# A change to a kernel

A Trainium2 kernel in raw Bass. Each change is traced through the code before it is run; then its result is given, and at the end why.

## The inputs

From the reference program:

~~~python
D_MODEL = 1024
BATCH = 1
SEQ = 256
DEPTH = 2
N_HEADS = 16
N_KV_GROUPS = 2
HEADS_PER_GROUP = N_HEADS // N_KV_GROUPS
HEAD_DIM = 64
N_KV_PARTS = 6
N_BRANCH = 3
L_CMP = 32
STRIDE_CMP = 16
L_SLC = 64
N_SEL = 16
WINDOW = 512
Q_CHUNK = 64
CONV_WIDTH = 31
FFN_HIDDEN = -(-(8 * D_MODEL) // (3 * 256)) * 256
EPS = 1e-6
NEG = -1e30
FORCE = 1e9
DEPTH_2 = 1
N_MEM = 256
D_MIX = D_MODEL
ML_HEADS = 4
ML_DH = D_MIX // 2 // ML_HEADS
ML_W = ML_HEADS * ML_DH
ML_CHUNK = 64
CONV_W = 4
FX_HEADS = 8
FX_DH = (D_MIX - ML_W) // FX_HEADS
FX_W = FX_HEADS * FX_DH
Q_BLOCK = 128
X_HEADS = 4
X_DH = D_MODEL // X_HEADS
D_FF = 4 * D_MODEL
IN_SIZES = (2 * ML_W, ML_W, ML_W, ML_HEADS, ML_HEADS, FX_W, FX_W, FX_W, FX_HEADS)
IN_COLS = 4 * ML_W + 2 * ML_HEADS + 3 * FX_W + FX_HEADS
_drawn_inputs = setup_inputs
def setup_inputs(seed=0):
    out = dict(first_inputs(seed))
    for name, value in second_inputs(seed + 1).items():
        if name != "x":
            out[name + "_2"] = value
    return out
def setup_inputs(seed=0):
    import zlib
    import numpy as np
    out = dict(_drawn_inputs(seed))
    spreads = {}
    factors = {'a_ln_b': 3.12,
     'cmp_pos_k': 8.0,
     'b_norm': 4.921,
     'ml_conv_b_2': 8.0,
     'ml_b_i_2': 64.0,
     'ml_b_f_2': 34.936,
     'fx_b_f_2': 26.168,
     'ln_x_2': 5.077,
     'ln_mem_2': 3.583}
    for name, (base, spread) in spreads.items():
        noise = np.random.default_rng([zlib.crc32(name.encode()), seed]).standard_normal(out[name].shape)
        drawn = base * np.exp(spread * noise) if base else spread * noise
        out[name] = __import__('jax').numpy.asarray(drawn.astype(out[name].dtype))
    for name, factor in factors.items():
        out[name] = (out[name] * factor).astype(out[name].dtype)
    return out
~~~

## The kernel

This version passes the check below. Parts that the changes do not touch are left out, as marked.

~~~python
from contextlib import ExitStack
import concourse.bass as bass
from concourse import mybir
F32 = mybir.dt.float32
F32R = mybir.dt.float32r
ACT = mybir.ActivationFunctionType
ALU = mybir.AluOpType
AX = mybir.AxisListType
P = 128
S, D = 256, 1024
TT = S // P
KT = D // P
EPS = 1e-6
NEG = -1e30
TAPS, TAPS2 = 31, 4
# ... lines 16 to 18 left out
HEADS, GROUPS, DH = 16, 2, 64
NCMP = 15
MLH, MLD = 4, 128
FXH = 8
XH = 4
# ... lines 24 to 30 stand in the diff
VECS = [("a_norm", 8), ("a_pw1_b", 16), ("a_dw_b", 8), ("a_ln_g", 8), ("a_ln_b", 8),
        ("kv_norm", 8), ("b_norm", 8), ("ffn_norm", 16), ("final_norm", 8), ("ln1_2", 8),
        ("ml_conv_b_2", 8), ("ln_x_2", 8), ("ln_mem_2", 8), ("ln2_2", 8)]
CONV, FFN0, NSA, FFN1, MID, IN2, MEM, CROSS, FF, LAST = range(10)
def build_kernel(nc, a, out):
    col, n = {}, 0
    for name, rows in VECS:
        col[name] = n
# ... lines 39 to 41 left out
    with ctx:
        def sb(name, shape, dt=F32):
            return ctx.enter_context(nc.sbuf_tensor(name, shape, dt))
        def halves(name, shape):
            return sb(name + "_hi", shape, F32R), sb(name + "_lo", shape, F32R)
        def sem(name):
            return ctx.enter_context(nc.semaphore(name))
        raw = [sb(f"raw{i}", [P, SLOT]) for i in range(RAWS)]
# ... lines 50 to 52 left out
        xn = halves("xn", [P, KT, S])
        ffa = halves("ffa", [P, 4, S])
        act = sb("act", [P, 7184])
        actf = act[:, :]
        PAD = TAPS - 1
# ... lines 58 to 64 left out
        ident = sb("ident", [P, P])
        ones = sb("ones", [P, P])
        mean_w = sb("mean_w", [P, P])
        vecT = sb("vecT", [P, P])
        tapT = sb("tapT", [P, KT, TAPS + TAPS2])
# ... lines 70 to 80 left out
        ptf = pt[:, :, :].rearrange("p a b -> p (a b)")
# ... lines 82 to 98 left out
        bank = [ctx.enter_context(nc.psum_tensor(f"bank{i}", [P, 512], F32)) for i in range(8)]
        def weights_of(i):
            return pt[:, i % 4, :] if i % 4 < 2 else scaled[:, i % 4 - 2, :]
        def scores_of(i):
            return soft[:, i % 4, :] if i % 4 < 3 else gain_row[:, 0:800]
        vecs = ptf[:, 0:P]
# ... lines 105 to 115 stand in the diff
        k2 = vf[:, 0:1024].rearrange("p (g b k) -> p g b k", g=GROUPS, b=2)
        vtok = vf[:, 1024:1536].rearrange("p (t b c) -> p t b c", t=TT, b=2)
        memk = actf[:, 0:2048].rearrange("p (f m) -> p f m", m=S)
        memv = actf[:, 2048:4096].rearrange("p (t c) -> p t c", t=TT)
        MLV = MLD + 1
        mlv = actf[:, 4096:4096 + TT * MLH * MLV].rearrange("p (t h c) -> p t h c", t=TT, c=MLV)
        mlo = actf[:, 5136:6160].rearrange("p (t c) -> p t c", t=TT)
        fxv = actf[:, 6160:7184].rearrange("p (t c) -> p t c", t=TT)
        row = scaled[0:FXH, :, :].rearrange("p a b -> p (a b)").rearrange("p (r t) -> p r t", t=S)
        memraw = actf[:, 0:2048].rearrange("p (t n) -> p t n", t=TT)
# ... lines 126 to 128 left out
        NSA_PIECES = [slice(256, 271), slice(0, 128), slice(128, 256),
                      slice(272, 287), slice(288, 544), slice(544, 800)]
        raw_loaded = [sem(f"raw_loaded{i}") for i in range(RAWS)]
# ... lines 132 to 139 left out
        small_loaded = sem("small_loaded")
        mem_loaded = sem("mem_loaded")
        gains_loaded = sem("gains_loaded")
        last_gain_loaded = sem("last_gain_loaded")
        xn_hi = sem("xn_hi")
# ... lines 145 to 150 stand in the diff
        o_hi = sem("o_hi")
        gates_copied = sem("gates_copied")
        out_stored = sem("out_stored")
        pool_step = sem("pool_step")
        consts_built = sem("consts_built")
# ... lines 156 to 162 left out
        xn_ready = sem("xn_ready")
        acc_done = sem("acc_done")
        out_ready = sem("out_ready")
        pre_turned = sem("pre_turned")
        pre_copied = sem("pre_copied")
# ... lines 168 to 175 stand in the diff
        squared = sem("squared")
        squares_summed = sem("squares_summed")
        halved = sem("halved")
        std_ready = sem("std_ready")
        normed = sem("normed")
# ... lines 181 to 307 left out
        def splitter(emit):
            at = [0]
# ... lines 310 to 329 left out
        def h_count(k, t):
            return TT * h_order.index(k) + t + 1
# ... lines 332 to 335 left out
        def tok(t):
            return slice(P * t, P * t + P)
        block = ctx.enter_context(nc.Block())
        vec_loads, tap_loads = [], []
        for name, rows in VECS:
            s = a[name]
            vec_loads.append((vecs[col[name]:col[name] + rows, :],
                              s.rearrange("(k p) -> k p", p=P) if len(s.shape) == 1 else
                              s.rearrange("a (k p) -> (a k) p", p=P)))
        tap_loads.append((taps[0:TAPS, :], a["a_dw_w"][0]))
        tap_loads.append((taps[TAPS:TAPS + TAPS2, :], a["ml_conv_w_2"][0]))
        for b, name in enumerate(("cmp_pos_k", "cmp_pos_v")):
            for g in range(2):
                tap_loads.append((pos[:, P * b + DH * g:P * b + DH * g + DH], a[name]))
        pool_loads, act_loads, sp_loads = vec_loads[0:3], vec_loads[3:9], vec_loads[9:]
        @block.sync
        def _(sp):
# ... lines 353 to 358 stand in the diff
                    if is_split[last]:
# ... lines 360 to 365 stand in the diff
                    for dst, src in sp_loads:
                        sp.dma_start(dst, src).then_inc(vecs_loaded_sp, 16)
                    for dst, src in tap_loads:
                        sp.dma_start(dst, src).then_inc(taps_loaded, 16)
            for t in range(TT):
                sp.wait_ge(out_ready, t + 1)
                sp.dma_start(out[0].rearrange("(t p) n -> p t n", p=P)[:, t, :],
                             scaled[:, t, :]).then_inc(out_stored, 16)
            sp.wait_ge(out_stored, 32)
        @block.gpsimd
        def _(pool):
            nc.gpsimd.memset(ident[:, :], 0.0).then_inc(pool_step, 1)
# ... lines 378 to 380 left out
            nc.gpsimd.affine_select(out=ident[:, :], in_=ident[:, :], compare_op=ALU.not_equal, fill=1.0,
                                    base=0, pattern=[[-1, P]], channel_multiplier=1).then_inc(consts_built, 1)
            for dst, src in pool_loads:
                pool.dma_start(dst, src).then_inc(vecs_loaded_pool, 16)
            def root(k):
                for t in range(TT):
                    c = TT * k + t
                    pool.wait_ge(ss_ready, c + 1)
                    nc.gpsimd.tensor_scalar(msq[:, c:c + 1], ssq[:, c:c + 1], EPS, None,
                                            ALU.add).then_inc(ms_ready, 1)
# ... lines 391 to 406 left out
            def mask(m, pattern, base, step):
                nc.gpsimd.affine_select(out=m, in_=m, compare_op=ALU.is_ge, fill=NEG, base=base,
                                        pattern=pattern, channel_multiplier=step).then_inc(consts_built, 1)
# ... lines 410 to 420 left out
            for i in range(HEADS):
                slope = 2.0 ** (-8.0 * (i + 1) / HEADS)
                nc.gpsimd.tensor_scalar(biases[:, i, 0:3 * P], dist8[:, :], slope, None, ALU.mult)
                nc.gpsimd.tensor_scalar(biases[:, i, 3 * P:3 * P + 32],
                                        dist8c[:, :, :].rearrange("p a b -> p (a b)"), slope, None,
                                        ALU.mult).then_inc(bias_built, 1)
            pool.wait_ge(h_ready, h_count(NSA, 0))
            nc.gpsimd.memset(ptf[:, 0:2 * 32 * 2 * NCMP], 0.0).then_inc(window_zero, 1)
# ... lines 429 to 431 left out
            nc.gpsimd.tensor_scalar(den[:, 4, :], den[:, 3, :], 1.0 / MLD, EPS, ALU.mult,
                                    ALU.add).then_inc(ml_ms, 1)
# ... lines 434 to 438 left out
        def _(sc):
            for dst, src in act_loads:
                sc.dma_start(dst, src).then_inc(vecs_loaded, 16)
            def split(c, m):
                sc.wait_ge(raw_loaded[c % RAWS], loads_through(c))
# ... lines 444 to 446 left out
                nc.scalar.activation(split_slot[m % SPLITS][0][:, 0:n], raw[c % RAWS][:, 0:n],
                                     ACT.Copy).then_inc(split_hi, 1)
            through = splitter(split)
            def squares(k, src, ready, together=False):
                idx = turning.index(k) if k in turning else None
                def diagonal(t):
# ... lines 453 to 455 left out
                    nc.scalar.activation(root_diag[:, t, :], ident[:, :], ACT.Copy,
                                         scale=rstd[:, TT * k + t:TT * k + t + 1]).then_inc(root_diag_ready, 1)
                for t in range(TT):
                    ready(t)
                    nc.scalar.activation(scaled[:, t, :], src[:, t, :], ACT.Square, scale=D ** -0.5,
# ... lines 461 to 469 left out
            def take_hi(k, which=0):
                name, off = gains[k][which]
                for n in range(4):
                    if which == 0:
                        sc.wait_ge(turned, 4 * turning.index(k) + n + 1)
                    for kt in (2 * n, 2 * n + 1):
                        g = col[name] + off + kt
                        x = nc.scalar.activation(xn[0][:, kt, :], bank[n][:, S * (kt % 2):S * (kt % 2) + S], ACT.Copy,
                                                 scale=vecT[:, g:g + 1])
                    x.then_inc(xn_hi, 1)
                if k in stage_before and which == 0:
                    through(last_before(k) + 3)
            sc.wait_ge(consts_built, 1)
            squares(CONV, h, lambda t: sc.wait_ge(x_loaded[t], 16), together=True)
# ... lines 484 to 497 stand in the diff
                if ft >= 4:
                    sc.wait_ge(glu_done, ft - 3)
# ... lines 500 to 509 stand in the diff
            sc.dma_start(pw2_row, a["a_pw2_b"]).then_inc(small_loaded, 16)
            sc.wait_ge(pads_zero, 1)
# ... lines 512 to 528 stand in the diff
                                     ACT.Square).then_inc(squared, 1)
            sc.wait_ge(stat_done, 2)
            nc.scalar.activation(softf[:, 0:S], bank[1][:, 0:S], ACT.Sqrt, bias=eps_col[:, :]).then_inc(std_ready, 1)
            for ft in range(KT):
                sc.wait_ge(normed, ft // 2 + 1)
                nc.scalar.activation(v[:, ft, :], v[:, ft, :], ACT.Silu,
                                     bias=vecT[:, col["a_ln_b"] + ft:col["a_ln_b"] + ft + 1],
                                     scale=vecT[:, col["a_ln_g"] + ft:col["a_ln_g"] + ft + 1]
                                     ).then_inc(silu_ready, 1)
            def ffn_act(which):
                stage = f"ffn{which}"
                for ft in range(FT):
                    through(chunk_of[stage + "_in"][ft] + 2)
                    n, b = UP0[stage] + ft, slice(S * (ft % 4), S * (ft % 4) + S)
                    sc.wait_ge(up_done, n + 1)
                    nc.scalar.activation(softf[:, b], bank[ft % 4][:, 0:S], ACT.Silu).then_inc(gate_act, 1)
                    sc.wait_ge(glu_done, n + 1)
                    if ft >= 4:
                        sc.wait_ge(*freed[chunk_of[stage + "_out"][ft // 2 - 2]])
                    nc.scalar.activation(ffa[0][:, ft % 4, :], ptf[:, b], ACT.Copy).then_inc(ffa_hi, 1)
# ... lines 549 to 553 left out
            def nsa_exp(i):
                s = scores_of(i)
                sc.wait_ge(shifted, i + 1)
                for n, piece in enumerate(NSA_PIECES):
                    x = nc.scalar.activation(s[:, piece], s[:, piece], ACT.Exp, scale=-1.0,
                                             bias=nmax[:, i % 2, n:n + 1], accum_out=rsum[:, i % 2, n:n + 1])
# ... lines 560 to 563 left out
            for half in range(2):
                nc.scalar.activation(k2[DH * half:DH * half + DH, 1, :, :].rearrange("p b k -> p (b k)"),
                                     bank[5][DH:P, :], ACT.Copy).then_inc(kv_act, 1)
# ... lines 567 to 573 left out
            for b in range(4):
# ... lines 575 to 578 left out
                nc.scalar.activation(qTf[:, 512 * b:512 * b + 512], bank[Q_BANK[b]][:, :],
                                     ACT.Copy).then_inc(q_ready, 1)
                if b == 0:
# ... lines 582 to 584 left out
                    nc.scalar.activation(vcmp[:, :], bank[7][0:NCMP, P:2 * P], ACT.Copy).then_inc(kv_act, 1)
            def nsa_evac(i):
# ... lines 587 to 591 left out
                nc.scalar.activation(dst[0:NCMP, 768 + P:1024], bank[5][0:NCMP, 384:512],
                                     ACT.Copy).then_inc(pt_act, 1)
            def out_hi(pv, dst, src):
                sc.wait_ge(pv_done, pv)
                nc.scalar.activation(dst, src, ACT.Copy).then_inc(o_hi, 1)
# ... lines 597 to 609 left out
            sc.dma_start(gain_row[:, :], a["final_norm"].rearrange("(a n) -> a n", a=1)
                         .broadcast_to([P, D])).then_inc(gains_loaded, 16)
# ... lines 612 to 616 left out
            sc.dma_start(gain_row[:, :], a["ln_f_2"].rearrange("(a n) -> a n", a=1)
                         .broadcast_to([P, D])).then_inc(last_gain_loaded, 16)
# ... lines 619 to 621 left out
            for b in range(4):
                through(chunk_of["ml_qk"][b] + 2)
                sc.wait_ge(in2_done, b + 1)
                nc.scalar.activation(u[:, 2 * b:2 * b + 2, PAD:PAD + S],
                                     bank[b][:, :].rearrange("p (f t) -> p f t", f=2),
                                     ACT.Copy).then_inc(in2_act, 1)
# ... lines 628 to 635 left out
            for b in range(4):
                through(chunk_of["fx_q"][0] + b + 2)
                sc.wait_ge(in2_done, 7 + b)
                nc.scalar.activation(qTf[:, 512 * b:512 * b + 512], bank[b][:, :], ACT.Copy).then_inc(in2_act, 1)
# ... lines 640 to 646 left out
            def memory_evac(b):
# ... lines 648 to 650 left out
                nc.scalar.activation(dst, bank[XKV_BANK[b]][:, :], ACT.Copy).then_inc(xkv_act, 1)
# ... lines 652 to 657 left out
            def mlstm_exp(i):
# ... lines 659 to 661 left out
                nc.scalar.activation(w[:, S:3 * P], w[:, S:3 * P], ACT.Exp,
                                     bias=rcol[:, 1, i:i + 1]).then_inc(ml_exp, 1)
# ... lines 664 to 672 left out
            def fx_exp(i):
# ... lines 674 to 677 left out
                nc.scalar.activation(s[:, P:3 * P], s[:, P:3 * P], ACT.Exp, scale=-1.0,
                                     bias=nmax[:, i % 2, 1:2],
                                     accum_out=rsum[:, i % 2, 1:2]).then_inc(exp_done, 1)
            def fx_evac(i):
# ... lines 682 to 687 left out
                nc.scalar.activation(pt[:, i % 2, 0:3 * P], bank[6 + i % 2][:, 0:3 * P],
                                     ACT.Copy).then_inc(pt_act, 1)
# ... lines 690 to 701 left out
            for t in range(TT):
                sc.wait_ge(ml_turned, t + 1)
                nc.scalar.activation(xn[0][:, 0:MLH, tok(t)], bank[4 + t][:, :].rearrange("p (h c) -> p h c", h=MLH),
                                     ACT.Copy).then_inc(o_hi, 1)
# ... lines 706 to 715 left out
            for b in range(4):
# ... lines 717 to 721 left out
                nc.scalar.activation(qTf[:, 512 * b:512 * b + 512], bank[b][:, :], ACT.Copy).then_inc(q_ready, 1)
            def x_evac(i):
# ... lines 724 to 727 left out
                nc.scalar.activation(pt[:, i % 2, 0:512], bank[6 + i % 2][:, :], ACT.Copy).then_inc(pt_act, 1)
# ... lines 729 to 739 left out
            for g in range(D_FF // S):
# ... lines 741 to 745 left out
                sc.wait_ge(glu_done, n + 1)
                if g >= 2:
                    sc.wait_ge(*freed[chunk_of["ff_out"][g - 2]])
                nc.scalar.activation(ffa[0][:, 2 * (g % 2):2 * (g % 2) + 2, :].rearrange("p f t -> p (f t)"),
                                     ptf[:, 512 * (g % 4):512 * (g % 4) + 512], ACT.Copy).then_inc(ffa_hi, 1)
            h_squares(LAST)
        @block.vector
        def _(ve):
            links = [0]
            def link(x):
                links[0] += 1
                x.then_inc(dve_link, 1)
                ve.wait_ge(dve_link, links[0])
            def less_hi(dst, src, hi):
                return nc.vector.tensor_tensor(dst, src, hi.bitcast(F32), ALU.subtract)
            def split(c, m):
                ve.wait_ge(split_hi, m + 1)
                n, (hi, lo) = used_cols[c], split_slot[m % SPLITS]
                less_hi(lo[:, 0:n], raw[c % RAWS][:, 0:n], hi[:, 0:n]).then_inc(split_lo, 1)
            through = splitter(split)
            def take(k, which=0):
                name, off = gains[k][which]
                for n in range(4):
                    ve.wait_ge(xn_hi, xn_before[k] + 4 * which + n + 1)
                    for kt in (2 * n, 2 * n + 1):
                        g = col[name] + off + kt
                        x = nc.vector.scalar_tensor_tensor(
                            out=xn[1][:, kt, :], in0=bank[n][:, S * (kt % 2):S * (kt % 2) + S],
                            scalar=vecT[:, g:g + 1], in1=xn[0][:, kt, :].bitcast(F32),
                            op0=ALU.mult, op1=ALU.subtract)
                    x.then_inc(xn_ready, 1)
            def add(k):
                last = last_before(k)
                through(last + 1)
                for n, (t, c) in enumerate(ends(k)):
                    if t and c == (0 if k in (NSA, MID, LAST) else 1):
                        through(last + 2)
                    ve.wait_ge(acc_done, 4 * residuals.index(k) + n + 1)
                    part = h[:, t, 512 * c:512 * c + 512]
                    x = nc.vector.tensor_tensor(part, part, bank[4 + 2 * t + c][:, :], ALU.add)
                    if c == 1:
# ... lines 787 to 792 stand in the diff
            through(0)
            take(CONV)
            def glu_pw1(ft):
                through(chunk_of["pw1"][ft] + 2)
                ve.wait_ge(gate_act, ft + 1)
                b = col["a_pw1_b"] + ft
                nc.vector.scalar_tensor_tensor(
                    out=u[:, ft, PAD:PAD + S], in0=bank[ft % 4][:, 0:S], scalar=vecT[:, b:b + 1],
                    in1=softf[:, S * (ft % 4):S * (ft % 4) + S], op0=ALU.add, op1=ALU.mult).then_inc(glu_done, 1)
            glu_pw1(0)
            ve.wait_ge(pre_turned, 2)
            nc.vector.tensor_copy(tapT[:, :, :].rearrange("p k c -> p (k c)"),
                                  bank[5][:, 0:KT * (TAPS + TAPS2)]).then_inc(pre_copied, 1)
            ve.wait_ge(pre_turned, 3)
# ... lines 807 to 842 stand in the diff
            for j in range(2):
                part = v[:, 4 * j:4 * j + 4, :]
                nc.vector.tensor_tensor(part, part, bank[0][:, 0:S].unsqueeze(1).broadcast_to([P, 4, S]),
                                        ALU.subtract).then_inc(centred, 1)
            for j in range(2):
                ve.wait_ge(squared, j + 1)
                x = nc.vector.tensor_tensor(actf[:, D * j:D * j + 512], actf[:, D * j:D * j + 512],
                                            actf[:, D * j + 512:D * j + D], ALU.add)
# ... lines 851 to 853 left out
            link(x)
            link(nc.vector.tensor_tensor(actf[:, 0:512], actf[:, 0:512], actf[:, D:D + 512], ALU.add))
            nc.vector.tensor_tensor(actf[:, 0:S], actf[:, 0:S], actf[:, S:2 * S], ALU.add).then_inc(squares_summed, 1)
            ve.wait_ge(std_ready, 1)
            link(nc.vector.reciprocal(softf[:, S:2 * S], softf[:, 0:S]))
            def normalise(g):
                part = v[:, 2 * g:2 * g + 2, :]
                nc.vector.tensor_tensor(part, part, softf[:, S:2 * S].unsqueeze(1).broadcast_to([P, 2, S]),
                                        ALU.mult).then_inc(normed, 1)
            def silu_halves(g):
                ve.wait_ge(silu_ready, 2 * g + 2)
                part = (slice(None), slice(2 * g, 2 * g + 2))
# ... lines 866 to 878 left out
            def glu(which):
                stage = f"ffn{which}"
                for ft in range(FT):
# ... lines 882 to 884 left out
                    nc.vector.tensor_tensor(ptf[:, b], bank[ft % 4][:, S:2 * S], softf[:, b],
                                            ALU.mult).then_inc(glu_done, 1)
                    ve.wait_ge(ffa_hi, FT * which + ft + 1)
                    less_hi(ffa[1][:, ft % 4, :], ptf[:, b], ffa[0][:, ft % 4, :]).then_inc(ffa_ready, 1)
# ... lines 889 to 893 left out
            for b in range(2):
                kv = bank[4][:, S * b:S * b + S].rearrange("p (n l) -> p l n", l=16)
                for part in range(2):
                    ls = slice(16 * part, 16 * part + 16)
                    for g in range(GROUPS):
                        half = slice(DH * g, DH * g + DH)
                        nc.vector.tensor_tensor(window[half, b, ls, g, :], kv[half, :, part:part + NCMP],
                                                posT[half, b, ls].unsqueeze(2).broadcast_to([DH, 16, NCMP]),
                                                ALU.add).then_inc(window_ready, 1)
# ... lines 903 to 917 left out
            def nsa_shift(i):
# ... lines 919 to 922 left out
                for n, piece in enumerate(NSA_PIECES):
                    t, branch = n // 3, n % 3
                    if branch == 0:
                        src, bias = bank[i % 2][:, piece], biases[:, i, 3 * P + 16 * t:3 * P + 16 * t + NCMP]
                    elif t == 0:
                        src, bias = bank[i % 2][:, piece], biases[:, i, 0:P]
                    else:
                        src, bias = bank[2 + i % 2][:, S * (branch - 1):S * branch], biases[:, i, P:3 * P]
                    x = nc.vector.tensor_tensor_reduce(out=scores_of(i)[:, piece], in0=src, in1=bias,
                                                       scale=-DH ** -0.5, scalar=3e38, op0=ALU.add, op1=ALU.min,
# ... lines 933 to 937 left out
            def nsa_coef(i):
                ve.wait_ge(inverse_ready, i + 1)
                nc.vector.tensor_tensor(coef[:, i % 2, :].rearrange("p (t n) -> p t n", t=TT),
                                        rcol[:, 0, 0:6].rearrange("p (t n) -> p t n", t=TT),
                                        gate_of[:, :, :, i], ALU.mult).then_inc(coef_ready, 1)
# ... lines 943 to 983 left out
            for t in range(TT):
                ve.wait_ge(rstd_ready, TT * MID + t + 1)
                nc.vector.scalar_tensor_tensor(out=h[:, t, :], in0=h[:, t, :],
                                               scalar=rstd[:, TT * MID + t:TT * MID + t + 1], in1=gain_row[:, :],
                                               op0=ALU.mult, op1=ALU.mult).then_inc(h_ready, 1)
# ... lines 989 to 991 left out
            for group in range(2):
                through(chunk_of["ml_qk"][2 * group + 1] + 2)
                ve.wait_ge(in2_act, 2 * group + 2)
                for j in range(TAPS2):
                    for f in range(4):
                        ft = 4 * group + f
                        src = u[:, ft, PAD - TAPS2 + 1 + j:PAD - TAPS2 + 1 + j + S]
                        tap = tapT[:, ft, TAPS + j:TAPS + j + 1]
# ... lines 1000 to 1033 left out
            nc.vector.scalar_tensor_tensor(out=row[:, 2:4, :], in0=row[:, 0:2, :], scalar=-1.0, in1=row[:, 0:2, :],
                                           op0=ALU.mult, op1=ALU.min).then_inc(rows_done, 1)
            through(chunk_of["xkv_k"][3])
            ve.wait_ge(act_link, 1)
            nc.vector.tensor_scalar(row[:, 4:6, :], row[:, 2:4, :], 1.0, None, ALU.add).then_inc(rows_done, 1)
# ... lines 1039 to 1053 left out
            nc.vector.scalar_tensor_tensor(out=row[:, 2, :], in0=row[:, 5, :], scalar=-1.0, in1=row[:, 6, :],
                                           op0=ALU.mult, op1=ALU.subtract).then_inc(rows_done, 1)
# ... lines 1056 to 1059 left out
            def ml_shifted(i):
# ... lines 1061 to 1064 left out
                nc.vector.tensor_tensor(w[:, S:3 * P], m[:, P:S], causalT[:, S:3 * P], ALU.add).then_inc(ml_shift, 1)
            def ml_weighed(i):
# ... lines 1067 to 1069 left out
                nc.vector.scalar_tensor_tensor(out=pt[:, i % 2, 0:3 * P], in0=bank[2 * (i % 2)][:, 0:3 * P],
                                               scalar=MLD ** -0.5, in1=soft[:, i % 2, 0:3 * P],
                                               op0=ALU.mult, op1=ALU.mult).then_inc(ml_weight, 1)
# ... lines 1073 to 1099 left out
            def fx_shift(i):
# ... lines 1101 to 1105 left out
                nc.vector.tensor_tensor_reduce(out=s[:, 0:P], in0=b[:, 0:P], in1=causal[:, 0:P],
                                               scale=-DH ** -0.5, scalar=3e38, op0=ALU.add, op1=ALU.min,
                                               accum_out=nmax[:, i % 2, 0:1])
                nc.vector.tensor_tensor_reduce(out=s[:, P:3 * P], in0=b[:, P:3 * P], in1=causal[:, P:3 * P],
                                               scale=-DH ** -0.5, scalar=3e38, op0=ALU.add, op1=ALU.min,
# ... lines 1111 to 1125 left out
            for i in range(FXH):
# ... lines 1127 to 1132 left out
                if i == 1:
                    ve.wait_ge(act_link, 4)
                    nc.vector.tensor_reduce(den[:, 3, :], mlsq, AX.X, ALU.add).then_inc(ml_sq, 1)
                if i == 4:
# ... lines 1137 to 1139 left out
                    for t in range(TT):
                        nc.vector.tensor_tensor(numv[:, t, :, 0:MLD], numv[:, t, :, 0:MLD],
                                                mlo[:, t, :].rearrange("p (h c) -> p h c", h=MLH),
                                                ALU.mult).then_inc(ml_out, 1)
# ... lines 1144 to 1150 left out
            def x_shift(i):
# ... lines 1152 to 1154 left out
                nc.vector.tensor_scalar(nmax[:, i % 2, 2:4], nmax[:, i % 2, 0:2], XSCALE, None,
                                        ALU.mult).then_inc(shifted, 1)
# ... lines 1157 to 1174 left out
            for g in range(D_FF // S):
# ... lines 1176 to 1178 left out
                nc.vector.scalar_tensor_tensor(out=ptf[:, b], in0=bank[g % 4][:, :], scalar=0.0,
                                               in1=softf[:, 512 * (g % 3):512 * (g % 3) + 512],
                                               op0=ALU.max, op1=ALU.mult).then_inc(glu_done, 1)
# ... lines 1182 to 1187 left out
            for t in range(TT):
                ve.wait_ge(rstd_ready, TT * LAST + t + 1)
                nc.vector.scalar_tensor_tensor(out=scaled[:, t, :], in0=h[:, t, :],
                                               scalar=rstd[:, TT * LAST + t:TT * LAST + t + 1], in1=gain_row[:, :],
                                               op0=ALU.mult, op1=ALU.mult).then_inc(out_ready, 1)
        @block.tensor
        def _(te):
            mm = nc.tensor.matmul
            turn_of = [0]
            def weights(stage, n, k, unsplit=False):
# ... lines 1198 to 1200 left out
                if not is_split[c]:
                    te.wait_ge(raw_loaded[c % RAWS], loads_through(c))
# ... lines 1203 to 1205 left out
            def used(c, x):
# ... lines 1207 to 1272 left out
            def down(stage, g, count, ready):
                c, w = weights(stage, g, 2)
                te.wait_ge(ffa_ready, ready)
                for t in range(TT):
                    for half in range(2):
                        for q in range(2):
                            kt = 2 * g + q
                            x = mm3(bank[4 + 2 * t + half][:, :], part(ffa, ALL, kt % 4, tok(t)),
                                    part(w, ALL, q, slice(512 * half, 512 * half + 512)),
# ... lines 1282 to 1284 left out
                if 2 * g + 2 < count:
                    used(c, x)
# ... lines 1287 to 1290 left out
            nc.tensor.transpose(bank[4][:, 0:P], vecs, ident[:, :]).then_inc(pre_turned, 1)
            turn(CONV)
            def turn_taps():
                te.wait_ge(taps_loaded, 16 * len(tap_loads))
                m = TAPS + TAPS2
                for k in range(KT):
                    x = nc.tensor.transpose(bank[5][:, m * k:m * k + m], taps[:, P * k:P * k + P], ident[0:m, 0:m])
                x.then_inc(pre_turned, 1)
# ... lines 1299 to 1329 stand in the diff
            mm(bank[1][:, 0:S], mean_w[:, :], actf[:, 0:S], start=True, stop=True).then_inc(stat_done, 1)
            te.wait_ge(small_loaded, 16 * 6)
            residual_product("pw2", bias=True, ready=lambda kt: (silu_lo, kt // 2 + 1))
            def ffn(k, which):
                stage = f"ffn{which}"
                turn(k)
                for g in range(FC + 1):
                    if g < FC:
                        for ft in (2 * g, 2 * g + 1):
                            feature_pair(stage + "_in", ft, ft % 4,
                                         (glu_done, UP0[stage] + ft - 3) if ft >= 4 else None,
# ... lines 1341 to 1347 left out
            c, w = weights("kv", 2, KT)
            for t in range(TT):
                x = tokens(bank[6][:, S * t:S * t + S], w, ALL, t)
            used(c, x)
# ... lines 1352 to 1410 left out
            def nsa_pv(p):
# ... lines 1412 to 1425 left out
                for e in range(2):
                    mm(dst[e], vcmp[:, d], w[e][0:NCMP, 768:1024], start=False, stop=True).then_inc(pv_done, 1)
# ... lines 1428 to 1470 left out
            def mlstm_score(i):
# ... lines 1472 to 1476 left out
                mm(s[:, S:3 * P], v[:, 4 + i, P:S], v[:, i, P:S], start=True, stop=True).then_inc(ml_score, 1)
            def mlstm_pv(i):
# ... lines 1479 to 1484 left out
                mm(dst[:, MLV:2 * MLV], p[:, S:3 * P], mlv[:, 1, i, :], start=False, stop=True).then_inc(ml_num, 1)
            te.wait_ge(xkv_act, 3)
            te.wait_ge(qk_ready, KT)
# ... lines 1488 to 1535 left out
            def fx_pv(i):
# ... lines 1537 to 1543 left out
                mm(dst[:, P:S], fxv[:, 1, d], pt[:, i % 2, S:3 * P], start=False, stop=True).then_inc(pv_done, 1)
# ... lines 1545 to 1587 left out
            def x_pv(i):
                te.wait_ge(pt_act, HEADS + FXH + i + 1)
                for half in range(2):
                    at = S * i + P * half
# ... lines 1592 to 1629 left out
~~~

## The check

Each version is built for the chip and then run in the instruction-level simulator with its race detector on. The run must end, and the outputs must be finite and agree with the reference within bounds. A version can fail by a data race, a semaphore race, a deadlock, NaN or inf, wrong values, a read of memory that it has not written, or a refusal by the build. The simulator fills memory that was never written with NaN and refuses most reads of bytes that still belong to an earlier tile.

## Change 1, to the kernel above

~~~diff
--- before.py
+++ after.py
@@ -24,7 +24,6 @@
 D_FF = 4 * D
 RAWS, SPLITS = 4, 3
 SLOT = 2048
-TAPG = 8
 XSCALE = (D // XH) ** -0.5
 Q_BANK = [0, 1, 4, 5]
 XKV_BANK = [0, 1, 2, 6, 4, 5, 4, 5]
@@ -105,11 +104,16 @@
         taps = vf[0:TAPS + TAPS2, 0:D]
         pos = ptf[0:32, 256:512]
         pw2_row = qT[0:1, 0:4, :].rearrange("p a b -> p (a b)")
-        CONV_DVE, SHARED, SHARED_TAPS = 4, 4, 28
-        pe_taps = {ft: list(range(SHARED_TAPS if ft == SHARED else 0, TAPS)) for ft in range(CONV_DVE, KT)}
-        groups = [(ft, js[i:i + TAPG]) for ft, js in pe_taps.items() for i in range(0, len(js), TAPG)]
-        NDIAG = 7
-        diag = actf[:, 0:NDIAG * TAPG * P].rearrange("p (g t c) -> p g t c", t=TAPG, c=P)
+        QUAD, NQ = 32, P // 32
+        ROUNDS, SPAN = 8, S + 28
+        CONV_DVE = [0, 1, 2]
+        CONV_PE = [3, 4, 5, 6, 7]
+        RING = 3
+        quad_u = actf[:, 0:RING * NQ * SPAN].rearrange("p (r a x) -> p r a x", a=NQ, x=SPAN)
+        at = RING * NQ * SPAN
+        quad_w = actf[:, at:at + RING * NQ * ROUNDS * QUAD].rearrange("p (r a j c) -> p r a j c", a=NQ, j=ROUNDS, c=QUAD)
+        quad_taps = ptf[:, 512:512 + NQ * KT * ROUNDS].rearrange("p (a f j) -> p a f j", a=NQ, f=KT)
+        quad_one = ptf[:, 768:768 + QUAD]
         window = ptf[:, 0:2 * 32 * 2 * NCMP].rearrange("p (b l g n) -> p b l g n", b=2, l=32, g=GROUPS)
         BIAS = 416
         biases = actf[:, 0:HEADS * BIAS].rearrange("p (h c) -> p h c", c=BIAS)
@@ -145,6 +149,11 @@
         ffa_hi = sem("ffa_hi")
         ffa_ready = sem("ffa_ready")
         conv_link = sem("conv_link")
+        quad_set = sem("quad_set")
+        quad_taps_turned = sem("quad_taps_turned")
+        quad_built = sem("quad_built")
+        quad_loaded = [sem(f"quad_loaded{i}") for i in range(RING)]
+        quad_done = sem("quad_done")
         conv_dve = sem("conv_dve")
         silu_hi = sem("silu_hi")
         silu_lo = sem("silu_lo")
@@ -168,8 +177,6 @@
         up_done = sem("up_done")
         gate_act = sem("gate_act")
         glu_done = sem("glu_done")
-        diag_built = sem("diag_built")
-        diag_used = sem("diag_used")
         conv_out = sem("conv_out")
         stat_done = sem("stat_done")
         centred = sem("centred")
@@ -353,6 +360,19 @@
             for t in range(TT):
                 sp.dma_start(h[:, t, :], a["x"][0].rearrange("(t p) n -> p t n", p=P)[:, t, :]
                              ).then_inc(x_loaded[t], 16)
+            def shift_copies(n):
+                ft, slot = CONV_PE[n], n % RING
+                sp.wait_ge(glu_done, ft + 1)
+                if n == 0:
+                    sp.wait_ge(quad_set, NQ)
+                if n >= RING:
+                    sp.wait_ge(quad_done, n - RING + 1)
+                for g in range(NQ):
+                    w = SPAN - (g == NQ - 1)
+                    for q in range(NQ):
+                        sp.dma_start(quad_u[QUAD * g:QUAD * g + QUAD, slot, q, 0:w],
+                                     u[QUAD * q:QUAD * q + QUAD, ft, g:g + w]).then_inc(quad_loaded[slot], 16)
+            conv_at = {ft + RAWS + 1: n for n, ft in enumerate(CONV_PE)}
             for c, parts in enumerate(chunks):
                 if c >= RAWS:
                     last = c - RAWS
@@ -360,6 +380,8 @@
                         sp.wait_ge(*lo_count(last))
                     else:
                         sp.wait_ge(*freed[last])
+                if c in conv_at:
+                    shift_copies(conv_at[c])
                 for place, src in parts:
                     sp.dma_start(place(raw[c % RAWS]), src).then_inc(raw_loaded[c % RAWS], 16)
                 if c == 0:
@@ -484,14 +506,6 @@
             through(0)
             sc.wait_ge(pre_copied, 1)
             take_hi(CONV)
-            def diagonals(g):
-                ft, js = groups[g]
-                if g >= NDIAG:
-                    sc.wait_ge(diag_used, g - NDIAG + 1)
-                for q, j in enumerate(js):
-                    x = nc.scalar.activation(diag[:, g % NDIAG, q, :], ident[:, :], ACT.Copy,
-                                             scale=tapT[:, ft, j:j + 1])
-                x.then_inc(diag_built, 1)
             for ft in range(KT):
                 through(chunk_of["pw1"][ft] + 2)
                 sc.wait_ge(up_done, ft + 1)
@@ -500,10 +514,6 @@
                 nc.scalar.activation(softf[:, S * (ft % 4):S * (ft % 4) + S], bank[ft % 4][:, S:2 * S], ACT.Sigmoid,
                                      bias=vecT[:, col["a_pw1_b"] + 8 + ft:col["a_pw1_b"] + 9 + ft]
                                      ).then_inc(gate_act, 1)
-                if ft == 0:
-                    sc.wait_ge(pre_copied, 3)
-                if ft < NDIAG:
-                    diagonals(ft)
             through(chunk_of["pw2"][2])
             for b, name in enumerate(("phi_k_w2", "phi_v_w2")):
                 sc.dma_start(phi2[:, b, :], a[name]).then_inc(small_loaded, 16)
@@ -512,17 +522,11 @@
             for b, (name, m) in enumerate((("fx_b_f_2", FXH), ("ml_b_f_2", MLH), ("ml_b_i_2", MLH))):
                 sc.dma_start(gate_bias[0:m, b:b + 1], a[name].rearrange("a n -> n a")).then_inc(small_loaded, 16)
             sc.dma_start(gain_ml[:, :], a["ml_norm_2"].broadcast_to([P, MLH * MLD])).then_inc(gains_loaded, 16)
-            built = NDIAG
-            for ft in range(CONV_DVE, KT):
-                used = max(g for g in range(len(groups)) if groups[g][0] == ft) + 1
-                while built < min(used + NDIAG, len(groups)):
-                    diagonals(built)
-                    built += 1
-                if ft != SHARED:
-                    sc.wait_ge(diag_used, used)
-                    nc.scalar.activation(v[:, ft, :], bank[ft][:, 0:S], ACT.Identity,
-                                         bias=vecT[:, col["a_dw_b"] + ft:col["a_dw_b"] + ft + 1]
-                                         ).then_inc(conv_out, 1)
+            for n, ft in enumerate(CONV_PE):
+                sc.wait_ge(quad_done, n + 1)
+                nc.scalar.activation(v[:, ft, :], bank[4 + n % 4][:, 0:S], ACT.Identity,
+                                     bias=vecT[:, col["a_dw_b"] + ft:col["a_dw_b"] + ft + 1]
+                                     ).then_inc(conv_out, 1)
             for j in range(2):
                 sc.wait_ge(centred, j + 1)
                 nc.scalar.activation(actf[:, D * j:D * j + D], vf[:, D * j:D * j + D],
@@ -787,6 +791,8 @@
                         x.then_inc(h_ready, 1)
             nc.vector.memset(gate_bias[:, :], 0.0).then_inc(pads_zero, 1)
             nc.vector.memset(u[:, :, 0:PAD], 0.0).then_inc(pads_zero, 1)
+            for r in range(RING):
+                nc.vector.memset(quad_u[P - QUAD:P, r, :, SPAN - 1:SPAN], 0.0).then_inc(quad_set, 1)
             ve.wait_ge(pre_turned, 1)
             nc.vector.tensor_copy(vecT[:, :], bank[4][:, 0:P]).then_inc(pre_copied, 1)
             ve.wait_ge(pre_copied, 1)
@@ -807,36 +813,49 @@
             nc.vector.tensor_copy(posT[:, :, :].rearrange("p b l -> p (b l)"), bank[6][:, 0:64]).then_inc(pre_copied, 1)
             glu_pw1(1)
             ve.wait_ge(pre_copied, 3)
-            tasks = [lambda ft=ft: glu_pw1(ft) for ft in range(2, KT)]
+            for g in range(NQ):
+                q = slice(QUAD * g, QUAD * g + QUAD)
+                x = nc.vector.tensor_copy(quad_one[q, :], ident[q, q])
+            link(x)
+            ve.wait_ge(quad_taps_turned, 1)
+            link(nc.vector.tensor_copy(quad_taps[:, :, :, :].rearrange("p a f j -> p (a f j)"),
+                                       bank[7][:, 0:NQ * KT * ROUNDS]))
+            link(nc.vector.memset(quad_taps[P - QUAD:P, :, :, ROUNDS - 1:ROUNDS], 0.0))
+            def quad_weights(n):
+                if n >= RING:
+                    ve.wait_ge(quad_done, n - RING + 1)
+                shape = [P, NQ, ROUNDS, QUAD]
+                nc.vector.tensor_tensor(quad_w[:, n % RING, :, :, :],
+                                        quad_taps[:, :, CONV_PE[n], :].unsqueeze(3).broadcast_to(shape),
+                                        quad_one[:, :].unsqueeze(1).unsqueeze(1).broadcast_to(shape),
+                                        ALU.mult).then_inc(quad_built, 1)
+            tasks = []
+            for ft in range(2, KT):
+                tasks.append(lambda ft=ft: glu_pw1(ft))
+                if ft - 2 < len(CONV_PE):
+                    tasks.append(lambda n=ft - 2: quad_weights(n))
             tasks += [lambda j=j: through(chunk_of["pw2"][j]) for j in range(3)]
             ve.wait_ge(glu_done, 2)
             taps_done, tap_done = 0, {}
-            for fts in ((0, 1), (2, 3, SHARED)):
-                for j in range(TAPS):
-                    if j % 4 == 3 and tasks:
-                        tasks.pop(0)()
-                    if SHARED in fts and j == SHARED_TAPS:
-                        fts = fts[:-1]
-                    for f, ft in enumerate(fts):
-                        tap, dst, src = tapT[:, ft, j:j + 1], v[:, ft, :], u[:, ft, j:j + S]
-                        b = col["a_dw_b"] + ft
-                        if j == 0:
-                            ve.wait_ge(glu_done, ft + 1)
-                            x = nc.vector.tensor_scalar(dst, src, tap, vecT[:, b:b + 1], ALU.mult, ALU.add)
-                        else:
-                            ve.wait_ge(conv_link, tap_done[ft])
-                            x = nc.vector.scalar_tensor_tensor(out=dst, in0=src, scalar=tap, in1=dst,
-                                                               op0=ALU.mult, op1=ALU.add)
-                        if j == TAPS - 1:
-                            x.then_inc(conv_dve, 1)
-                        else:
-                            taps_done += 1
-                            tap_done[ft] = taps_done
-                            x.then_inc(conv_link, 1)
-            ve.wait_ge(diag_used, 1 + max(g for g in range(len(groups)) if groups[g][0] == SHARED))
-            ve.wait_ge(conv_link, tap_done[SHARED])
-            nc.vector.tensor_tensor(v[:, SHARED, :], v[:, SHARED, :], bank[SHARED][:, 0:S],
-                                    ALU.add).then_inc(conv_dve, 1)
+            for j in range(TAPS):
+                if j % 2 == 1 and tasks:
+                    tasks.pop(0)()
+                for ft in CONV_DVE:
+                    tap, dst, src = tapT[:, ft, j:j + 1], v[:, ft, :], u[:, ft, j:j + S]
+                    b = col["a_dw_b"] + ft
+                    if j == 0:
+                        ve.wait_ge(glu_done, ft + 1)
+                        x = nc.vector.tensor_scalar(dst, src, tap, vecT[:, b:b + 1], ALU.mult, ALU.add)
+                    else:
+                        ve.wait_ge(conv_link, tap_done[ft])
+                        x = nc.vector.scalar_tensor_tensor(out=dst, in0=src, scalar=tap, in1=dst,
+                                                           op0=ALU.mult, op1=ALU.add)
+                    if j == TAPS - 1:
+                        x.then_inc(conv_dve, 1)
+                    else:
+                        taps_done += 1
+                        tap_done[ft] = taps_done
+                        x.then_inc(conv_link, 1)
             for task in tasks:
                 task()
             ve.wait_ge(stat_done, 1)
@@ -1299,31 +1318,49 @@
                 for b in range(2):
                     x = nc.tensor.transpose(bank[6][:, 32 * b:32 * b + 32], pos[:, P * b:P * b + P], ident[0:32, 0:32])
                 x.then_inc(pre_turned, 1)
+            def turn_quads():
+                te.wait_ge(pre_copied, 2)
+                for q in range(NQ):
+                    for g in range(NQ):
+                        x = mm(bank[7][QUAD * g:QUAD * g + QUAD, KT * ROUNDS * q:KT * ROUNDS * q + KT * ROUNDS],
+                               ident[:, QUAD * q:QUAD * q + QUAD], tapT[:, :, g:g + 4 * ROUNDS:4],
+                               start=True, stop=True)
+                x.then_inc(quad_taps_turned, 1)
+            def conv(n):
+                slot = n % RING
+                te.wait_ge(quad_built, n + 1)
+                te.wait_ge(quad_loaded[slot], 16 * NQ * NQ * (n // RING + 1))
+                if n >= 4:
+                    te.wait_ge(conv_out, n - 3)
+                for j in range(ROUNDS):
+                    for q in range(NQ):
+                        x = mm(bank[4 + n % 4][QUAD * q:QUAD * q + QUAD, 0:S], quad_w[:, slot, q, j, :],
+                               quad_u[:, slot, q, 4 * j:4 * j + S], start=j == 0, stop=j == ROUNDS - 1)
+                x.then_inc(quad_done, 1)
             for ft in range(KT):
                 feature_pair("pw1", ft, ft % 4, (glu_done, ft - 3) if ft >= 4 else None,
                              xn_before[CONV] if ft == 0 else None)
                 if ft == 0:
                     turn_taps()
+                if ft == 1:
+                    turn_quads()
+                if ft == KT - 2:
+                    conv(0)
+            for n in range(1, len(CONV_PE)):
+                conv(n)
             def mean(ft, dst, src, stage):
                 x = mm(dst, mean_w[:, :], src, start=ft == 0, stop=ft == KT - 1)
                 if ft == KT - 1:
                     x.then_inc(stat_done, 1)
             te.wait_ge(pads_zero, 2)
             te.wait_ge(consts_built, 9)
-            for g, (ft, js) in enumerate(groups):
-                te.wait_ge(glu_done, ft + 1)
-                te.wait_ge(diag_built, g + 1)
-                for q, j in enumerate(js):
-                    x = mm(bank[ft][:, 0:S], diag[:, g % NDIAG, q, :], u[:, ft, j:j + S],
-                           start=j == pe_taps[ft][0], stop=j == TAPS - 1)
-                x.then_inc(diag_used, 1)
             te.wait_ge(glu_done, KT)
-            order = list(range(SHARED + 1, KT)) + list(range(SHARED + 1))
+            order = sorted(range(KT), key=lambda ft: (CONV_PE + CONV_DVE).index(ft))
             for n, ft in enumerate(order):
-                if ft > SHARED:
-                    te.wait_ge(conv_out, ft - SHARED)
+                if ft in CONV_PE:
+                    te.wait_ge(conv_out, CONV_PE.index(ft) + 1)
                 else:
-                    te.wait_ge(conv_dve, ft + 1)
+                    te.wait_ge(conv_dve, CONV_DVE.index(ft) + 1)
                 x = mm(bank[0][:, 0:S], mean_w[:, :], v[:, ft, :], start=n == 0, stop=n == KT - 1)
             x.then_inc(stat_done, 1)
             te.wait_ge(squares_summed, 1)
~~~

### Trace

**Step 1, the hunks.**
- Constants: `TAPG` goes.
- Views: `diag` and its groups are replaced by `quad_u` and `quad_w` in `actf`, and by `quad_taps` and `quad_one` in `ptf`.
- Semaphores: `quad_set`, `quad_taps_turned`, `quad_built`, `quad_loaded[0..2]` and `quad_done` are added; `diag_built` and `diag_used` are removed.
- SP: `shift_copies(n)` issues 16 DMAs from `u` to `quad_u`, before chunks 8 to 12.
- ACT: the diagonals go; `v` is evacuated from `bank[4 + n % 4]` after `quad_done`.
- DVE start: memsets of the last `quad_u` column, incrementing `quad_set`.
- DVE middle: `quad_one`, `quad_taps` and `quad_weights` are built; the tap loop covers channel tiles 0, 1, 2.
- PE: `turn_quads` writes bank 7, `conv(n)` writes banks 4 to 7, and the mean order changes.

**Step 2, views.** SPAN = 256 + 28 = 284. `quad_u` takes 3·4·284 = 3408 columns. `quad_w` takes 3·4·8·32 = 3072 more, ending at 6480 of 7184. `quad_taps` is `ptf` 512 to 768, and `quad_one` is 768 to 800. `vecs` is 0 to 128 and `pos` is 256 to 512, so none of these overlap. The window view already reaches column 1920 of `ptf`, so there is room.

**Step 3, convolution arithmetic.** Is the decomposition right? The DMA puts `u[32q+c, ft, g+x]` at `quad_u[32g+c, slot, q, x]`. Round j reads x from 4j to 4j+255, which supplies tap 4j+g. For j = 0, g = 0 this is tap 0; for j = 3, g = 2 it is tap 14; for j = 7, g = 3 it would be tap 31, outside the 31 taps.
That weight is cleared by `memset(quad_taps[P - QUAD:P, :, :, ROUNDS - 1:ROUNDS], 0.0)`. Its data reaches column 283. The g = 3 DMA has w = 283 and ends at `u` column 286 = PAD + S, so column 283 comes only from the new memset. Values are right, provided that memset lands first.

**Step 4, tap turning.** `tapT[:, :, g:g + 4 * ROUNDS:4]` for g = 3 runs 3, 7, …, 31, inside 35 columns. The identity slice has K = 128, M = 32; the output is partitions 32g to 32g+31, columns 64q to 64q+63. That gives `quad_taps[32g+c, q, f, j]` = tap g+4j of channel 32q+c, as wanted. Start partitions 0, 32, 64, 96 match the column tiles the Trainium skill (TensorE page) allows. The moving operand has two free dimensions and the output one; both count 64 elements. No printed line shows whether the builder minds, so this stays a small open risk.

**Step 5, PSUM groups in `conv`.** Do four `start` matmuls in one bank wipe each other? Each q writes its own 32-partition quadrant. The Trainium skill (PSUM page) states that clearing acts on the bank times the quadrants written. For a fixed q, j = 0 starts and j = 1 to 7 accumulate; the other three quadrants are independent. No fault here.

**Step 6, bank reuse.** `conv(0)` uses bank 4, whose vector transposes were copied at `pre_copied` 1; PE has waited for 2 in `turn_quads`. Bank 5 is covered by the same wait. For bank 6 (n = 2), `quad_built` comes after `ve.wait_ge(pre_copied, 3)`. For bank 7 (n = 3), the quad-tap copy was linked before any `quad_built`. At n = 4, bank 4 waits for `conv_out` ≥ 1. All five hold.

**Step 7, weight writes.** `quad_weights(0)` reads `quad_taps` and `quad_one`, both linked. Output and inputs are [128, 4, 8, 32], with three free dimensions. The Trainium skill (DVE operands page) calls tensor-tensor a form with three 3-D patterns, which this fits. Slot reuse at n = 3 waits for `quad_done` 1, and at n = 4 for 2.
Could the wait at n = 3 block DVE for ever by itself? The GLU tasks before it are `glu_pw1` 2 to 5. PE needs feature pair 6, with `glu_done` ≥ 3, before `conv(0)`. `glu_pw1(5)` has already called `through(chunk_of["pw1"][5] + 2)`. This needs no later GLU, so the ring wait is satisfiable if the shifted copies arrive.

**Step 8, do the shifted copies arrive?** `conv_at` maps ft + 5 to n: chunk 8 gives n = 0 with ft = 3 and slot 0, chunk 10 gives n = 2 with ft = 5, and chunk 12 gives n = 4 with ft = 7. At chunk 8 SP executes `sp.wait_ge(glu_done, 4)`, which the task queue can reach. Next, with n = 0, it executes `sp.wait_ge(quad_set, NQ)`, and NQ = P // 32 = 4.

The increments come from:
`for r in range(RING):` / `nc.vector.memset(quad_u[P - QUAD:P, r, :, SPAN - 1:SPAN], 0.0).then_inc(quad_set, 1)`.
RING = 3. r = 0 brings the semaphore to 1, r = 1 to 2 and r = 2 to 3. Does anything else raise it? `quad_set` is a name this diff creates, and every line that uses it therefore stands in the diff: the declaration, this increment and the SP wait. The four copies into `quad_one` go through `link(x)`, which raises `dve_link`, and only for the last copy. `turn_quads` raises `quad_taps_turned`. The value stops at 3, and the wait asks for 4.

**Step 9, consequences.** SP never passes that wait. Its 16 copies for n = 0 are never issued, so `quad_loaded[0]` stays 0, and chunk 8 is not loaded either. PE reaches `conv(0)` after feature pair 6 and waits for `quad_loaded[0]` ≥ 16·16·1 = 256. `quad_done` stays 0. DVE stops at `quad_weights(3)`, waiting for `quad_done` 1, if not earlier on a missing chunk. ACT waits too, in its splits or for `quad_done`. No engine can add the missing increment; the hang does not depend on timing. The kernel has weights after the eight chunks of `pw1`, so chunk 8 is certainly among the chunks.

**Step 10, the remaining places.** Pad reads by the DMAs wait on `glu_done`, raised by DVE instructions after the pad memset. ACT's evacuation order and the mean order agree: `CONV_PE.index(ft) + 1` runs 1 to 5. `conv_dve` for tiles 0, 1, 2 is raised in that order in the last tap trip, giving 1, 2, 3. The squares overwrite `actf` only after `centred`, which follows `stat_done` 1 and so all of `conv`. Pool's wait before writing `biases` is left out.

**Step 11, weighing.** The quad arithmetic, banks and ring hold. The certain fault is the count on `quad_set`: at most 3 against a wait for 4. It is met before any shifted data exists, on every schedule. A build refusal over the operand shapes of `turn_quads` would come earlier, but no printed line supports one. The forecast is a hang.

Verdict before the run: it deadlocks (chance of passing: 2 in 100).

### Result

The version deadlocked.

~~~text
DeadlockException: Deadlock detected!
simulate(): machine quiescent with 21 timeline(s) still parked — deadlock:
  core 0 I-2144: parked on SemWait { wait: SyncWait { sync_type: semaphore, id: 150, ant_name: Some("glu_done"), wait_mode: sem_ge_imm, wait_value: Some(3), wait_reg: None }, receive_overhead_ns: 7 }
  core 0 I-4024: parked on SemWait { wait: SyncWait { sync_type: semaphore, id: 105, ant_name: Some("split_lo"), wait_mode: sem_ge_imm, wait_value: Some(5), wait_reg: None }, receive_overhead_ns: 12 }
  core 0 I-581: parked on SemWait { wait: SyncWait { sync_type: semaphore, id: 138, ant_name: Some("ss_ready"), wait_mode: sem_ge_imm, wait_value: Some(3), wait_reg: None }, receive_overhead_ns: 35 }
[cut]
~~~

## Trying a fix

The message, cut after three of 21 waits and naming no engine, leaves `glu_done` below 3. Vector calls `glu_pw1(0)` and `glu_pw1(1)`, reaching 2. At j = 0 its loop covers tiles 0, 1, 2; `ve.wait_ge(glu_done, ft + 1)` asks for 3, but only `glu_pw1(2)`, first in `tasks`, supplies that, and tasks pop at odd j. Vector waits on itself; `CONV_DVE = [0, 1, 2]` in one pass set it off. `split_lo` 5 and `ss_ready` 3 are likely followers. Step 7 assumed those tasks ran. Step 8's slip is separate and also certain: three `quad_set` increments, from RING, against a wait for NQ = 4. A repair must run the first task before the loop, which keeps the task order, and wait for RING, the number of memsets.

~~~diff
--- before.py
+++ after.py
@@ -365,5 +365,5 @@
                 sp.wait_ge(glu_done, ft + 1)
                 if n == 0:
-                    sp.wait_ge(quad_set, NQ)
+                    sp.wait_ge(quad_set, RING)
                 if n >= RING:
                     sp.wait_ge(quad_done, n - RING + 1)
@@ -836,5 +836,6 @@
                     tasks.append(lambda n=ft - 2: quad_weights(n))
             tasks += [lambda j=j: through(chunk_of["pw2"][j]) for j in range(3)]
-            ve.wait_ge(glu_done, 2)
+            tasks.pop(0)()
+            ve.wait_ge(glu_done, 3)
             taps_done, tap_done = 0, {}
             for j in range(TAPS):
~~~

`glu_pw1(2)` now raises `glu_done` to 3 before tile 2 is read, and SP passes at three memsets. The 13 remaining tasks fit the 15 odd trips. `quad_weights(3)` follows `glu_pw1(5)`, so chunk 8's copies and `conv(0)` can finish; `quad_weights(4)` needs only `conv(1)`, whose copies need `glu_done` 5. The risk is a race or a chunk dependency in left-out lines, first exercised now. A pass is more likely than not. Chance of passing: 80 in 100.

The patched version passed the check.

The run confirms that the two edits together suffice in the simulator; it was not run on a chip. Neither edit was tested alone, so the need for each rests on the code's order and counts. The patch cures both hangs and keeps the quad convolution. It orders a little more than the fault needs: the first taps of tiles 0 and 1 now come after `glu_pw1(2)`, which only tile 2 needs. So "must run the first task before the loop" was too strict: `glu_pw1(2)` only has to come before the first tap of tile 2.

## Why change 1 failed

The deciding rule is the code's own program order: an engine cannot pass a wait whose only increment stands behind it in the same stream. A chip would hang too, for that reason.

Before the change, the loop ran tiles 0 and 1 first and tiles 2, 3 and `SHARED` afterwards, with all six queued GLU tasks popped during the first of the two passes.

The second fault falls under a counting rule: a wait for at least a count passes only if the increments from all sources together add up to that count. That hang lay behind the first, since SP needs four GLU increments before it reaches it.

The trace in hindsight. The forecast of a hang was right, but step 8 decided on a real second fault, and `sp.wait_ge(glu_done, ft + 1)` for ft = 3 stands before it.
Step 8: "which the task queue can reach" is false; the count stops at 2.
Step 9: "PE reaches `conv(0)` after feature pair 6" is false, because pair 6 needs a third GLU increment. "DVE stops at `quad_weights(3)`" is false; it stops at j = 0, ft = 2, before any task.
Step 11: "It is met before any shifted data exists" is false, since SP never came to the `quad_set` wait in this run.
The patched version settles step 4's doubt about operand shapes in `turn_quads` for this build and simulator.

To carry over. When a loop that pops queued tasks gets a different set of tiles, run its first trip by hand and check that no wait needs an increment, directly or through another engine, from a task that the same engine pops only after that wait. After one hang is found on one queue, check the waits ahead of it on that queue before calling it first.
